# A change to a kernel

A Trainium2 kernel in raw Bass. Each change is traced through the code before it is run; then its result is given, and at the end why.

## The inputs

From the reference program:

~~~python
D_MODEL = 1024
BATCH = 1
SEQ = 256
DEPTH = 2
GRID_W = 64
CTX_LEN = 256
N_MIXERS = 2
N_HEADS = 16
N_KV_HEADS = 4
HEAD_DIM = 64
GROUP = N_HEADS // N_KV_HEADS
Q_WIDTH = N_HEADS * HEAD_DIM
KV_WIDTH = N_KV_HEADS * HEAD_DIM
WINDOW = 128
BLOCK = 128
SPAN = BLOCK + 2 * WINDOW
ROPE_BASE = 10000.0
AXIS_DIM = HEAD_DIM // 2
FOURIER_GROUPS = 4
FOURIER_GROUP_CH = D_MODEL // FOURIER_GROUPS
D_FF = 2816
N_MOD = 9
LN_EPS = 1e-5
ALPHA = (2.0 * DEPTH) ** 0.25
BETA = (8.0 * DEPTH) ** -0.25
NEG_INF = -1e30
N_ATTN_LAYERS = (DEPTH + N_MIXERS - 1) // N_MIXERS
N_FOURIER_LAYERS = (DEPTH + N_MIXERS - 2) // N_MIXERS
CHUNK = GRID_W
N_EVEN = (DEPTH + 1) // 2
N_ODD = DEPTH // 2
EPS = 1e-6
GDN_HEADS = 4
GDN_DK = 128
GDN_DV = 128
GDN_QK = GDN_HEADS * GDN_DK
GDN_V = GDN_HEADS * GDN_DV
SHORT_CONV = 3
GLA_HEADS = 4
GLA_DK = 64
GLA_DV = 128
GLA_QK = GLA_HEADS * GLA_DK
GLA_V = GLA_HEADS * GLA_DV
GLA_GATE_RANK = 16
GLA_GATE_TAU = 16.0
AB_WIDTH = sum(AB_SIZES)
HY_ORDER = 2
def setup_inputs(seed=0):
    out = dict(first_inputs(seed))
    for name, value in second_inputs(seed + 1).items():
        if name != "x":
            out[name + "_2"] = value
    return out
def setup_inputs(seed=0):
    import zlib
    import numpy as np
    out = dict(_drawn_inputs(seed))
    spreads = {}
    factors = {'mod_b': 3.771,
     'attn_bqkv': 8.0,
     'attn_sink': 8.0,
     'c_ctx_2': 3.108,
     'norm1_w_2': 7.355,
     'norm2_w_2': 7.185,
     'gdn_norm_w_2': 8.0,
     'gla_gate_b_2': 8.0,
     'gla_norm_w_2': 8.0,
     'hy_pos_b1_2': 8.0,
     'hy_pos_b2_2': 8.0,
     'hy_pos_b3_2': 7.248,
     'hy_freq_2': 8.0,
     'final_norm_w_2': 2.817}
    for name, (base, spread) in spreads.items():
        noise = np.random.default_rng([zlib.crc32(name.encode()), seed]).standard_normal(out[name].shape)
        drawn = base * np.exp(spread * noise) if base else spread * noise
        out[name] = jnp.asarray(drawn.astype(out[name].dtype))
    for name, factor in factors.items():
        out[name] = (out[name] * factor).astype(out[name].dtype)
    return out
~~~

## The kernel

This version passes the check below. Parts that the changes do not touch are left out, as marked.

~~~python
import math
import numpy as np
import concourse.bass as bass
from concourse import mybir
from contextlib import ExitStack, contextmanager
F32 = mybir.dt.float32
F32R = mybir.dt.float32r
U32 = mybir.dt.uint32
ALU = mybir.AluOpType
ACT = mybir.ActivationFunctionType
AX = mybir.AxisListType
P = 128
D = 1024
DT = D // P
T = 256
TT = T // P
# ... lines 17 to 22 left out
LN_EPS, RMS_EPS = 1e-5, 1e-6
ALPHA = 4.0 ** 0.25
NEG = -1e30
CK = 64
class Counter:
    def __init__(self, sem):
        self.sem, self.base, self.pending = sem, 0, 0
    def advance(self, n):
        self.base += n
class Steps:
    def __init__(self, eng, counter):
        self.eng, self.counter, self.n = eng, counter, 0
# ... lines 35 to 38 left out
    def end(self):
        self.counter.pending += self.n
class Core:
    def __init__(self, nc, ctx, weights, plan):
        self.nc, self.ctx, self.weights = nc, ctx, weights
        self.counters = {}
        self.plan = plan
        self.at = 0
# ... lines 47 to 53 left out
        self.ps = [ctx.enter_context(nc.psum_tensor(f"bank{b}", [P, 512], F32)) for b in range(8)]
    def sb(self, name, shape, dt=F32):
        return self.ctx.enter_context(self.nc.sbuf_tensor(name, shape, dt))
    def counter(self, name):
        if name not in self.counters:
            self.counters[name] = Counter(self.ctx.enter_context(self.nc.semaphore(name)))
        return self.counters[name]
    @contextmanager
    def block(self):
        with self.nc.Block() as block:
            yield block
        for s in self.counters.values():
            s.base, s.pending = s.base + s.pending, 0
    def acc(self, j):
        return self.ps[j // 2][:, (j % 2) * T:(j % 2) * T + T]
    def load(self, sp, i, slot):
        if self.last_in[slot] is not None:
            sp.wait_ge(self.used.sem, self.last_in[slot] + 1)
        sp.dma_start(self.wbuf[:, slot, :], self.weights[i, :, :]).then_inc(self.loaded[slot].sem, 16)
        self.last_in[slot] = i
        self.loads[slot] += 1
# ... lines 75 to 108 left out
def ffn(core, h, f, m=0):
    nc, used = core.nc, core.used
    wsplit, hs, hids, sg, tmp, side = f["wsplit"], f["hs"], f["hids"], f["sg"], f["tmp"], f["side"]
# ... lines 112 to 123 left out
    with core.block() as block:
        @block.sync
        def _(sp):
            core.load_ahead(sp)
# ... lines 128 to 170 left out
        def _(act):
            for k in range(DT):
                nc.scalar.copy(hs[:, 0, k, :], h[:, k, :]).then_inc(h_hi.sem, 1)
            def hi(c, place, r=0, first=False):
# ... lines 175 to 177 left out
                nc.scalar.copy(wsplit[:, c % S, 0, :], raw).then_inc(split_hi.sem, 1)
# ... lines 179 to 199 left out
        def _(dve):
# ... lines 201 to 204 left out
            def lo(c, place, r=0):
# ... lines 206 to 209 left out
            def gate(p, par, t, freed=None):
# ... lines 211 to 217 left out
                nc.vector.tensor_copy(hids[:, par, t, 0, :], tmp[:, t, :]).then_inc(hid_hi.sem, 1)
# ... lines 219 to 243 left out
            with dve.Fori(0, rounds) as r:
                for q in range(6):
# ... lines 246 to 248 left out
                    lo(8 + q, place_dve(q), r)
# ... lines 250 to 252 left out
            lo(32, rounds * body + place_dve(0))
            gate(PAIRS - 1, 0, 1, mbase + 3 * (PAIRS - 1) - 1)
            modulation_products(10 * m, rounds * body + place_dve(0) + 1)
    split_hi.advance(3 * PAIRS), multiplied.advance(3 * PAIRS)
    h_hi.advance(DT), h_split.advance(DT)
    for x in (silu_ready, gated, hid_hi, hid_ready):
# ... lines 259 to 290 stand in the diff
            last = core.nc.tensor.matmul(out, w[:, k * 2 * P + j * P:k * 2 * P + j * P + P], h[:, k, :],
                                         start=(k == 0), stop=(k == DT - 1))
    return last
def linear(core, h, name="linear"):
    nc, used = core.nc, core.used
    with core.block() as block:
        @block.sync
        def _(sp):
            core.load_ahead(sp)
        @block.tensor
        def _(pe):
            for c in range(4):
                w = core.chunk(pe, c)
                linear_tiles(core, pe, w, h, [core.acc(2 * c), core.acc(2 * c + 1)]).then_inc(used.sem, 1)
    core.stage_done()
def modulation(core, cpad, bias, mod, first, nch, partial):
    nc, used = core.nc, core.used
    parts_ready, turned = core.counter("mod_partial_copied"), core.counter("mod_turned")
    finished = core.counter("mod_finished")
    with core.block() as block:
        @block.sync
        def _(sp):
            core.load_ahead(sp)
        @block.tensor
        def _(pe):
            def turn(n):
# ... lines 317 to 321 left out
                last.then_inc(turned.sem, 1)
            for n in range(nch):
# ... lines 324 to 326 left out
                for k in range(DT):
                    g = k % 4
                    last = nc.tensor.matmul(core.ps[4 + n % 2][32 * g:32 * g + 32, 0:2 * P], cpad[:, k, :],
                                            w[:, k * 2 * P:(k + 1) * 2 * P], start=(k < 4), stop=(k >= 4),
                                            tile_position=(0, 32 * g))
# ... lines 332 to 336 left out
        def _(act):
            for n in range(nch):
                act.wait_ge(used.sem, used.base + n + 1)
                if n >= 2:
                    act.wait_ge(turned.sem, turned.base + n - 1)
                nc.scalar.copy(partial[:, n % 2, :], core.ps[4 + n % 2][:, 0:2 * P]).then_inc(parts_ready.sem, 1)
        @block.vector
        def _(dve):
            dve.wait_ge(turned.sem, turned.base + nch)
            at = slice(2 * first, 2 * (first + nch))
            nc.vector.tensor_tensor(mod[:, at, :], core.ps[7][:, 0:4 * nch].rearrange("p (m i) -> p m i", i=2),
                                    bias[:, at].unsqueeze(2).broadcast_to([P, 2 * nch, 2]),
                                    ALU.add).then_inc(finished.sem, 1)
    parts_ready.advance(nch), turned.advance(nch), finished.advance(1)
    core.stage_done()
def layer_norm(core, x, gate, g, b, y_modulation, h, diff, sq, rstd):
# ... lines 353 to 357 left out
    with core.block() as block:
        @block.tensor
        def _(pe):
            for j in range(DT):
                pe.wait_ge(mixed.sem, mixed.base + j + 1)
                last = nc.tensor.matmul(mean, core.ones_mean[:, :], x[:, j, :], start=(j == 0), stop=(j == DT - 1))
            last.then_inc(mean_done.sem, 1)
            for j in range(DT):
                pe.wait_ge(sq_done.sem, sq_done.base + j + 1)
                last = nc.tensor.matmul(var, core.ones_mean[:, :], sq[:, j, :], start=(j == 0), stop=(j == DT - 1))
            last.then_inc(var_done.sem, 1)
        def modulate(dve, j):
            scale, shift = y_modulation
            dve.wait_ge(x_done.sem, x_done.base + j + 1)
            nc.vector.tensor_scalar(h[:, j, :], x[:, j, :], scale[:, j:j + 1], shift[:, j:j + 1],
                                    ALU.mult, ALU.add).then_inc(h_done.sem, 1)
        @block.vector
        def _(dve):
            for j in range(DT):
                nc.vector.scalar_tensor_tensor(x[:, j, :], core.acc(j), gate[:, j:j + 1], x[:, j, :],
                                               ALU.mult, ALU.add).then_inc(mixed.sem, 1)
# ... lines 379 to 382 left out
            nc.vector.reciprocal(rstd[:, :], rstd[:, :]).then_inc(rstd_done.sem, 1)
# ... lines 384 to 391 left out
        def _(act):
# ... lines 393 to 396 left out
            nc.scalar.activation(rstd[:, :], var, ACT.Sqrt, bias=core.ln_eps).then_inc(rstd_done.sem, 1)
            for j in range(DT):
                act.wait_ge(unit_done.sem, unit_done.base + j + 1)
                nc.scalar.activation(x[:, j, :], diff[:, j, :], ACT.Identity, scale=g[:, j:j + 1],
                                     bias=b[:, j:j + 1]).then_inc(x_done.sem, 1)
# ... lines 402 to 405 left out
def rms_norm(core, x, gate, scale, shift, h, sq, rstd):
# ... lines 407 to 410 left out
    with core.block() as block:
        @block.tensor
        def _(pe):
            for j in range(DT):
                pe.wait_ge(sq_done.sem, sq_done.base + j + 1)
                last = nc.tensor.matmul(ms, core.ones_mean[:, :], sq[:, j, :], start=(j == 0), stop=(j == DT - 1))
            last.then_inc(var_done.sem, 1)
        @block.vector
        def _(dve):
            if gate is not None:
                for j in range(DT):
                    nc.vector.scalar_tensor_tensor(x[:, j, :], core.acc(j), gate[:, j:j + 1], x[:, j, :],
                                                   ALU.mult, ALU.add).then_inc(mixed.sem, 1)
            dve.wait_ge(rstd_done.sem, rstd_done.base + 1)
            nc.vector.reciprocal(rstd[:, :], rstd[:, :]).then_inc(rstd_done.sem, 1)
# ... lines 426 to 429 left out
        def _(act):
# ... lines 431 to 435 left out
            nc.scalar.activation(rstd[:, :], ms, ACT.Sqrt, bias=core.rms_eps).then_inc(rstd_done.sem, 1)
            for j in range(DT):
                act.wait_ge(unit_done.sem, unit_done.base + j + 1)
                nc.scalar.activation(h[:, j, :], sq[:, j, :], ACT.Identity, scale=scale[:, j:j + 1],
                                     bias=0.0 if shift is None else shift[:, j:j + 1]).then_inc(h_done.sem, 1)
# ... lines 441 to 444 left out
def attention(core, h, hc, out, a):
    nc, used = core.nc, core.used
    q, kk, v, tmp = a["q"], a["k"], a["v"], a["tmp"]
    bq, bk = core.col("bq"), core.col("bk")
    projected, biased = core.counter("attn_projected"), core.counter("attn_biased")
    turned, roped = core.counter("attn_rotated"), core.counter("attn_roped")
    with core.block() as block:
        @block.sync
        def _(sp):
            core.load_ahead(sp)
# ... lines 455 to 471 left out
        def _(dve):
# ... lines 473 to 478 left out
            for s in range(2):
                for t in range(2):
                    nc.vector.tensor_scalar(kk[:, s, t, :], core.ps[4 + s][:, t * T:t * T + T], bk[:, t:t + 1],
                                            None, ALU.add).then_inc(biased.sem, 1)
            dve.wait_ge(used.sem, used.base + 6)
            for s in range(2):
                for t in range(TT):
                    nc.vector.tensor_tensor(v[:, s, t, :], core.ps[6 + s][:, t * T:t * T + T], a["bv"][:, :],
                                            ALU.add).then_inc(biased.sem, 1)
    core.stage_done()
    biased.advance(DT + 8)
    with core.block() as block:
        pairs = [q[:, 2 * t:2 * t + 2, :] for t in range(DT // 2)] + [kk[:, 0, :, :]]
        flat = lambda x: x.rearrange("p a t -> p (a t)")
        @block.tensor
        def _(pe):
            for n, x in enumerate(pairs):
                nc.tensor.matmul(core.ps[n][:, :], a["swap"][:, :], flat(x), start=True, stop=True)\
                    .then_inc(turned.sem, 1)
        @block.vector
        def _(dve):
            step = Steps(dve, roped)
            both = lambda x: x.unsqueeze(1).broadcast_to([P, 2, T])
            for n, x in enumerate(pairs):
                dve.wait_ge(turned.sem, turned.base + n + 1)
                step(nc.vector.tensor_tensor(tmp[:, :, :], core.ps[n][:, :].rearrange("p (a t) -> p a t", a=2),
                                             both(a["sin"]), ALU.mult))
                step(nc.vector.tensor_tensor(x, x, both(a["cos"]), ALU.mult))
                step(nc.vector.tensor_tensor(x, x, tmp[:, :, :], ALU.add))
            step.end()
    turned.advance(len(pairs))
    scores_ready, masked, max_ready = core.counter("attn_scores"), core.counter("attn_masked"), core.counter("attn_max")
    exp_done, p_ready, p_turned = core.counter("attn_exp"), core.counter("attn_p_ready"), core.counter("attn_p_turned")
    pt_ready, pv_done, o_copied = core.counter("attn_pt_ready"), core.counter("attn_pv_done"), core.counter("attn_o_copied")
    dsteps = core.counter("attn_dve_steps")
    sm, pt, st = a["sm"], a["pt"], a["stat"]
    units = [(t, e, b) for t in range(DT) for e in range(2) for b in range(TT)]
    N = len(units)
    with core.block() as block:
        @block.tensor
        def _(pe):
            def scores(u):
                t, e, b = units[u]
                lo = 64 * e
                if u >= 2:
                    pe.wait_ge(masked.sem, masked.base + u - 1)
                for s in range(2):
# ... lines 526 to 544 stand in the diff
                for c in range(4):
                    last = nc.tensor.matmul(core.ps[4 + t % 2][64 * e:64 * e + 64, b * P:b * P + P],
# ... lines 547 to 552 stand in the diff
            def top(u):
# ... lines 554 to 577 stand in the diff
        def _(act):
            def copy_out(t):
                act.wait_ge(pv_done.sem, pv_done.base + 4 * t + 4)
                nc.scalar.copy(out[:, t, :], core.ps[4 + t % 2][:, 0:T]).then_inc(o_copied.sem, 1)
            def turn_back(u):
                act.wait_ge(p_turned.sem, p_turned.base + u + 1)
                if u >= 2:
                    act.wait_ge(pv_done.sem, pv_done.base + u - 1)
                nc.scalar.copy(pt[:, u % 2, :], core.ps[2 + u % 2][:, :]).then_inc(pt_ready.sem, 1)
            for u in range(N):
# ... lines 588 to 597 stand in the diff
                        copy_out((u - 1) // 4 - 1)
            turn_back(N - 1)
            copy_out(DT - 2), copy_out(DT - 1)
    for s in (scores_ready, masked, max_ready, exp_done, p_ready, p_turned, pt_ready, pv_done):
        s.advance(N)
    o_copied.advance(DT)
def fourier(core, h, out, cs, uv):
# ... lines 605 to 607 left out
    G = D // 256
# ... lines 609 to 639 left out
        def _(act):
            for n in range(2 * G):
                g, t = n // 2, n % 2
                act.wait_ge(uv_ready.sem, uv_ready.base + n + 1)
                if g >= 2:
                    act.wait_ge(f_ready.sem, f_ready.base + g - 1)
                nc.scalar.copy(uv[:, g % 2, t, :, :].rearrange("p a n -> p (a n)"), core.ps[2 * (g % 2) + t][:, :])\
                    .then_inc(uv_copied.sem, 1)
        @block.vector
        def _(dve):
            for g in range(G):
                dve.wait_ge(f_ready.sem, f_ready.base + g + 1)
                nc.vector.tensor_copy(out[:, 2 * g:2 * g + 2, :].rearrange("p m t -> p (m t)"),
                                      core.ps[4 + g % 2][:, :]).then_inc(f_copied.sem, 1)
    uv_ready.advance(2 * G), uv_copied.advance(2 * G), f_ready.advance(G), f_copied.advance(G)
NG = 4
TK = 2 * TT
def ab_project(core, h, hc, b):
    nc, used = core.nc, core.used
    raw, qkv = b["raw"], b["qkv"]
    copied, conv, small, convd = (core.counter(n) for n in ("ab_copied", "ab_conv_steps", "ab_small_ready", "ab_conv_done"))
    padded, smalls = core.counter("ab_padded"), core.counter("ab_small_copied")
    with core.block() as block:
        @block.sync
        def _(sp):
            core.load_ahead(sp)
        @block.tensor
        def _(pe):
            def free(n):
                if n >= 8:
                    pe.wait_ge(copied.sem, copied.base + n - 7)
            n = 0
            for c in range(14):
                w = core.chunk(pe, c)
                if c in (10, 11):
                    for src in (hc, h):
# ... lines 676 to 680 left out
                        last.then_inc(used.sem if src is h else small.sem, 1)
                        n += 1
                else:
                    for src in ((hc, h) if c in (0, 1, 2, 3, 9) else (h,)):
                        free(n)
                        last = linear_tiles(core, pe, w, src, [core.ps[n % 8][:, 0:T], core.ps[n % 8][:, T:2 * T]])
                        last.then_inc(used.sem if src is h else small.sem, 1)
# ... lines 688 to 709 left out
        def _(act):
            for n, (c, src, nctx) in enumerate(order):
# ... lines 712 to 717 left out
                nc.scalar.copy(destination(c, src), core.ps[n % 8][:, :].rearrange("p (a t) -> p a t", a=2))\
                    .then_inc(copied.sem, 1)
# ... lines 720 to 723 left out
        def _(dve):
# ... lines 725 to 730 left out
            for i in range(20):
                c, src = (i // 2, 0) if i < 8 else ((4 + (i - 8) // 2, 1) if i < 12 else ((i - 12) // 2, 1))
                tile = i + 4 if i < 8 else i - 8
                dve.wait_ge(copied.sem, copied.base + n_of[(c, src)] + 1)
# ... lines 735 to 829 left out
        def _(act):
            for n, i in enumerate(tiles):
                nc.scalar.activation(b["sq12"][:, n, :], qkv[:, i, :], ACT.Square).then_inc(sq_d.sem, 1)
            for n, i in enumerate(tiles):
                act.wait_ge(sum_d.sem, sum_d.base + n // 2 + 1)
                query = 8 <= i < 12
                nc.scalar.activation(b["sq12"][:, n, :], core.ps[n // 2][:, (n % 2) * T:(n % 2) * T + T], ACT.Sqrt,
                                     scale=float(P) if query else 1.0, bias=core.q_eps if query else core.rms_eps)\
                    .then_inc(norm_d.sem, 1)
        @block.tensor
        def _(pe):
            for n in range(12):
                pe.wait_ge(sq_d.sem, sq_d.base + n + 1)
                last = nc.tensor.matmul(core.ps[n // 2][:, (n % 2) * T:(n % 2) * T + T], core.ones[:, :],
                                        b["sq12"][:, n, :], start=True, stop=True)
                if n % 2:
                    last.then_inc(sum_d.sem, 1)
        @block.vector
        def _(dve):
            step = Steps(dve, scaled)
            for n, i in enumerate(tiles):
                dve.wait_ge(norm_d.sem, norm_d.base + n + 1)
                step(nc.vector.reciprocal(b["sq12"][:, n, :], b["sq12"][:, n, :]))
                step(nc.vector.tensor_tensor(qkv[:, i, :], qkv[:, i, :], b["sq12"][:, n, :], ALU.mult))
            step.end()
    sq_d.advance(12), sum_d.advance(6), norm_d.advance(12)
def turn_tiles(core, pairs):
    nc = core.nc
    ready, copied = core.counter("tiles_turned"), core.counter("tiles_copied")
    with core.block() as block:
        @block.tensor
        def _(pe):
            for n, (ins, out) in enumerate(pairs):
                if n >= 4:
                    pe.wait_ge(copied.sem, copied.base + n - 3)
                for c, x in enumerate(ins):
                    last = nc.tensor.transpose(core.ps[n % 4][:, c * P:c * P + P], x, core.ident[:, :])
                last.then_inc(ready.sem, 1)
        @block.scalar
        def _(act):
            for n, (ins, out) in enumerate(pairs):
                act.wait_ge(ready.sem, ready.base + n + 1)
                nc.scalar.copy(out, core.ps[n % 4][:, :]).then_inc(copied.sem, 1)
# ... lines 873 to 881 left out
        def _(act):
            step = Steps(act, a_s)
            step(nc.scalar.activation(b["bg"][:, :, :], gc[:, 0, :, :], ACT.Exp))
            act.wait_ge(d_s.sem, d_s.base + 2)
            step(nc.scalar.activation(b["ed"][:, :, :], b["ed"][:, :, :], ACT.Exp))
            step.end()
        @block.vector
        def _(dve):
            step = Steps(dve, d_s)
            step(nc.vector.tensor_scalar(b["ngc"][:, :, :], gc[:, 0, :, :], -1.0, None, ALU.mult))
            step(nc.vector.tensor_tensor(b["ed"][:, :, :], gc[:, 1, :, :], gc[:, 0, :, :], ALU.subtract))
            dve.wait_ge(a_s.sem, a_s.base + 1)
            step(nc.vector.tensor_tensor(b["bg"][:, :, :], b["bg"][:, :, :], b["beta"][:, :, :], ALU.mult))
            step.end()
def gdn_tile(core, b, n):
    nc = core.nc
    g, beta, gc, rows, qkv = b["g"], b["beta"], b["gc"], b["rows"], b["qkv"]
# ... lines 899 to 905 left out
    jobs = [("l", d) for d in range(2)] + ([("a", d) for d in range(2)] if latent else [])
    with core.block() as block:
# ... lines 908 to 921 left out
        def _(act):
# ... lines 923 to 934 left out
            for m, (kind, d) in enumerate(jobs):
                act.wait_ge(ex_s.sem, ex_s.base + m + 1)
                src = gc[:, 0, :, :] if kind == "l" else b["ngc"][:, :, :]
                for h in range(NG):
                    last = nc.scalar.activation(b["dd"][:, m % 2, h, :], b["dd"][:, m % 2, h, :], ACT.Exp,
                                                bias=src[:, n, 4 * d + h:4 * d + h + 1])
                last.then_inc(dd_s.sem, 1)
        @block.vector
        def _(dve):
            def exponent(m):
# ... lines 945 to 949 left out
                mask = b["masks"][:, d, 0 if kind == "l" else 1, :].unsqueeze(1).broadcast_to([P, NG, P])
                nc.vector.tensor_tensor(b["dd"][:, m % 2, :, :], mask, rows[:, 4 * d:4 * d + 4, :],
                                        ALU.subtract if kind == "l" else ALU.add).then_inc(ex_s.sem, 1)
# ... lines 953 to 981 left out
def gdn_solve(core, b, tile):
# ... lines 983 to 986 left out
    sg = [{k: core.counter(f"{k}_{d}") for k in names} for d in range(2)]
    own = [core.counter(f"gdn_solve_dve_{d}") for d in range(2)]
    hs = [slice(i * P, i * P + P) for i in range(NG)]
    with core.block() as block:
# ... lines 991 to 1056 left out
        def _(dve):
            steps = [Steps(dve, own[d]) for d in range(2)]
            def mask(n, lv, d, out):
# ... lines 1060 to 1092 left out
def gdn_scan(core, b):
# ... lines 1094 to 1102 left out
    with core.block() as block:
        @block.tensor
        def _(pe):
            pe.wait_ge(z_s.sem, z_s.base + 1)
            for i in range(8):
                for d in range(2):
                    n, half = chunk_tile(order[d][i])
                    lo = CK * half
# ... lines 1111 to 1117 left out
                for d in range(2):
                    n, half = chunk_tile(order[d][i])
                    lo = CK * half
# ... lines 1121 to 1145 left out
        def _(dve):
            nc.vector.memset(s[:, :, :], 0.0).then_inc(z_s.sem, 1)
            dve.wait_ge(z_s.sem, z_s.base + 1)
            for i in range(8):
                for d in range(2):
                    n, half = chunk_tile(order[d][i])
                    lo = CK * half
# ... lines 1153 to 1155 left out
                    nc.vector.tensor_tensor(u[lo:lo + CK, d, :],
                                            b["u0"][lo:lo + CK, n, 4 * d:4 * d + 4, :].rearrange("p h t -> p (h t)"),
                                            core.ps[d][lo:lo + CK, :], ALU.subtract).then_inc(u_s[d].sem, 1)
# ... lines 1159 to 1176 left out
def gla_prepare(core, b):
# ... lines 1178 to 1182 left out
    with core.block() as block:
        @block.vector
        def _(dve):
# ... lines 1186 to 1192 left out
            for i in range(4):
                d, t = i // 2, i % 2
                end, mid = (CK - 1, CK // 2) if d == 0 else (0, CK // 2 - 1)
# ... lines 1196 to 1214 left out
        def _(act):
            step = Steps(act, a_s)
            act.wait_ge(d_s.sem, d_s.base + 4)
            for i in range(4):
                end = CK - 1 if i // 2 == 0 else 0
# ... lines 1220 to 1231 left out
        def _(pe):
            for i in range(4):
                for n in range(2):
                    for e in range(2):
                        last = nc.tensor.matmul(core.ps[2 * i + e][:, n * P:n * P + P],
                                                b["kr"][64 * e:64 * e + 64, i, n * P:n * P + P],
                                                b["qr"][64 * e:64 * e + 64, i, n * P:n * P + P], start=True, stop=True)
                last.then_inc(p_s.sem, 1)
# ... lines 1240 to 1250 left out
def gla_scan(core, b):
# ... lines 1252 to 1260 left out
    with core.block() as block:
        @block.tensor
        def _(pe):
# ... lines 1264 to 1273 left out
            for i in range(8):
                for d in range(2):
                    n, half = chunk_tile(order[d][i])
                    lo = CK * half
# ... lines 1278 to 1304 left out
def ab_merge(core, src, z, gain, sq):
    nc = core.nc
    squared, summed = core.counter("merge_squared"), core.counter("merge_sums")
    act_done, steps = core.counter("merge_act_done"), core.counter("merge_dve_steps")
    with core.block() as block:
        @block.scalar
        def _(act):
# ... lines 1312 to 1315 left out
            for h in range(NG):
                act.wait_ge(summed.sem, summed.base + h // 2 + 1)
                nc.scalar.activation(sq[:, h, :], core.ps[h // 2][:, (h % 2) * T:(h % 2) * T + T], ACT.Sqrt,
                                     scale=1.0 / P, bias=core.rms_eps).then_inc(act_done.sem, 1)
        @block.tensor
        def _(pe):
            for h in range(NG):
                pe.wait_ge(squared.sem, squared.base + h + 1)
                last = nc.tensor.matmul(core.ps[h // 2][:, (h % 2) * T:(h % 2) * T + T], core.ones[:, :], sq[:, h, :],
                                        start=True, stop=True)
                if h % 2:
                    last.then_inc(summed.sem, 1)
# ... lines 1328 to 1338 left out
def hyena_project(core, h, b):
    nc, used = core.nc, core.used
    raw, u = b["raw"], b["u"]
    copied, padded, steps = core.counter("hy_copied"), core.counter("hy_padded"), core.counter("hy_conv_steps")
    with core.block() as block:
        @block.sync
        def _(sp):
            core.load_ahead(sp)
        @block.tensor
        def _(pe):
            for c in range(12):
                w = core.chunk(pe, c)
                if c >= 8:
                    pe.wait_ge(copied.sem, copied.base + c - 7)
                linear_tiles(core, pe, w, h, [core.ps[c % 8][:, 0:T], core.ps[c % 8][:, T:2 * T]])\
                    .then_inc(used.sem, 1)
        @block.scalar
        def _(act):
            act.wait_ge(padded.sem, padded.base + 1)
            for c in range(12):
                act.wait_ge(used.sem, used.base + c + 1)
                nc.scalar.copy(raw[:, 2 * c:2 * c + 2, 1:T + 1], core.ps[c % 8][:, :].rearrange("p (a t) -> p a t", a=2))\
                    .then_inc(copied.sem, 1)
        @block.vector
        def _(dve):
# ... lines 1364 to 1368 left out
            for i in range(24):
                dve.wait_ge(copied.sem, copied.base + i // 2 + 1)
# ... lines 1371 to 1387 left out
        def _(pe):
            for i in range(3):
                lhs, rhs = ((b["hy_w1"], Z), (b["hy_w2"], hid), (b["hy_w3"], hid))[i]
                if i:
                    pe.wait_ge(a_s.sem, a_s.base + i)
                nc.tensor.matmul(core.ps[0][0:64, 0:T], lhs[:, :], rhs[:, :], start=True, stop=True).then_inc(p_s.sem, 1)
# ... lines 1394 to 1408 left out
        def _(act):
            for i in range(3):
                act.wait_ge(d_s.sem, d_s.base + 6 * (i + 1))
                nc.scalar.activation(hid[:, :], t1[:, :], ACT.Sin).then_inc(a_s.sem, 1)
    p_s.advance(3), a_s.advance(3)
def hyena_conv(core, b, n, z, gate, skip):
# ... lines 1415 to 1418 left out
    with core.block() as block:
        jobs = [(t, half) for t in range(TT) for half in range(2)]
        @block.tensor
        def _(pe):
            for m, (t, half) in enumerate(jobs):
                for dr in range(2):
                    at = (dr * 2 + n) * D + half * 512
                    last = nc.tensor.matmul(core.ps[2 * m + dr][:, :], b["hidden"][:, t * P:t * P + P],
                                            b["hy_filt"][:, at:at + 512], start=True, stop=True)
                last.then_inc(f_s.sem, 1)
# ... lines 1429 to 1447 left out
    with core.block() as block:
# ... lines 1449 to 1486 left out
        def _(act):
            m = 0
            for half in range(2):
                sl = slice(half * 512, half * 512 + 512)
                for f in range(2):
                    for ri in range(2):
                        act.wait_ge(kr_s.sem, kr_s.base + m + 1)
                        nc.scalar.copy(ks[:, f, ri, sl], core.ps[m % 4][:, :]).then_inc(kc_s.sem, 1)
                        m += 1
# ... lines 1496 to 1526 left out
COL_AT, NCOL = {}, 0
# ... lines 1528 to 1530 left out
def load(core, pairs, first=False):
    done = core.counter("inputs_loaded")
    with core.block() as block:
        @block.sync
        def _(sp):
            for dst, src in pairs:
                sp.dma_start(dst, src).then_inc(done.sem, 16)
            if first:
                core.load_first(sp, 0, 0)
            sp.wait_ge(done.sem, done.base + 16 * len(pairs))
    done.advance(16 * len(pairs))
SIDE = {0: (2, [(0, c) for c in range(20, 36)] + [(1, c) for c in range(6)]),
# ... lines 1543 to 1548 left out
def program(nc, a, out, until=99):
    with ExitStack() as ctx:
        core = Core(nc, ctx, a["weights"], PLAN)
        x = core.sb("x", [P, DT, T])
        cols = core.sb("cols", [P, NCOL])
        core.col = lambda name: cols[:, COL_AT[name][0]:COL_AT[name][0] + COL_AT[name][1]]
        mods = [core.sb(f"mod_{i}", [P, 72 if i < 2 else 48, 2]) for i in range(4)]
# ... lines 1556 to 1562 stand in the diff
        cpads = core.sb("silu_c", [P, 2, DT, 32])
        top = [0]
        space = {}
        @contextmanager
        def phase(name, size, splits):
            with ExitStack() as scope:
                get = lambda n, shape, dt: scope.enter_context(nc.sbuf_tensor(f"{name}_{n}", shape, dt))
                space["arena"], space["size"] = get("arena", [P, size], F32), size
                if splits:
                    space["splits"] = dict(wsplit=get("weights_split", [P, 3, 2, CH], F32R),
                                           hs=get("h_split", [P, 2, DT, T], F32R),
                                           hids=get("hidden_split", [P, 2, 2, 2, T], F32R))
                top[0] = 0
                yield
        def carve(*shape, parts=P):
            n = int(np.prod(shape))
            v = space["arena"][0:parts, top[0]:top[0] + n]
            top[0] += n
            assert top[0] <= space["size"], top[0]
# ... lines 1582 to 1587 left out
            return v
        def emit(v):
            done = core.counter("output_stored")
            with core.block() as block:
                @block.sync
# ... lines 1593 to 1600 stand in the diff
            with core.block() as block:
                @block.vector
                def _(dve):
                    nc.vector.memset(cpads[:, :, :, :], 0.0).then_inc(ready.sem, 1)
                @block.scalar
                def _(act):
                    act.wait_ge(ready.sem, ready.base + 1)
                    for i, name in enumerate(("c", "c_ctx", "c_2", "c_ctx_2")):
                        nc.scalar.activation(cpads[:, i // 2, :, i % 2], core.col(name), ACT.Silu).then_inc(ready.sem, 1)
            ready.advance(5)
        def vec(i, j, s=0):
            return mods[i][:, j * DT:(j + 1) * DT, s]
# ... lines 1613 to 1615 left out
                def _(dve):
                    step = Steps(dve, dsteps)
                    for o, i, op, other in ops:
                        if isinstance(other, float):
                            step(nc.vector.tensor_scalar(o, i, other, None, op))
                        else:
                            step(nc.vector.tensor_tensor(o, i, other, op))
                    step.end()
        D8 = lambda k: der[:, k * DT:(k + 1) * DT]
        def modulate(src, dst, scale, shift):
            m = core.counter("modulated")
            with core.block() as block:
                @block.vector
                def _(dve):
                    for j in range(DT):
                        nc.vector.tensor_scalar(dst[:, j, :], src[:, j, :], scale[:, j:j + 1], shift[:, j:j + 1],
                                                ALU.mult, ALU.add).then_inc(m.sem, 1)
            m.advance(DT)
        ln = lambda i, j: (core.col("ln_g")[:, (3 * i + j) * DT:(3 * i + j + 1) * DT],
                           core.col("ln_b")[:, (3 * i + j) * DT:(3 * i + j + 1) * DT])
        def modulation_of(i, first, n, base):
            top[0] = base
            partial = carve(2, 2 * P)
            modulation(core, cpads[:, i // 2, :, :], core.col(f"mod_b{i}"), mods[i], first, n, partial)
        def feed_forward(h, base, stage=None):
            top[0] = base
            f = dict(space["splits"], sg=carve(2, 2, T), tmp=carve(2, T), side=None)
            m, jobs = SIDE.get(stage, (0, []))
            if m:
                f["silu"] = cpads[:, jobs[0][0] // 2, :, 0]
                start = top[0]
                f["side"] = carve(PAIRS * m, 2 * P)
# ... lines 1648 to 1654 stand in the diff
                ops = {0: (D8(0), vec(i, 1, s), ALU.add, 1.0), 1: (D8(1), vec(i, 4, s), ALU.add, 1.0),
                       3: (D8(3), vec(i, 2, s), ALU.mult, 0.5 / ALPHA), 4: (D8(4), vec(i, 5, s), ALU.mult, 1.0 / ALPHA)}
                if 2 in which:
                    ops |= {2: (D8(2), vec(i, 7, s), ALU.add, 1.0), 5: (D8(5), vec(i, 8, s), ALU.mult, 0.5 / ALPHA)}
# ... lines 1659 to 1668 stand in the diff
            layer_norm(core, cx, D8(3), *ln(0, 0), (D8(1), vec(0, 3, 1)), hc, diff, sq, rstd)
            derive(scales(0, 0, range(6)))
            modulate(x, h, D8(0), vec(0, 0))
            diff, sq, rstd = feed_forward(h, base, 1)
            layer_norm(core, x, D8(3), *ln(0, 0), (D8(1), vec(0, 3)), h, diff, sq, rstd)
# ... lines 1674 to 1681 stand in the diff
                        (at["swap"], a["swap"]), (at["bv"], a["bv"]), (at["sink"], a["sink"])])
            attention(core, h, hc, o, at)
            modulation_of(2, 0, 8, base)
            linear(core, o)
            top[0] = base
            layer_norm(core, x, D8(4), *ln(0, 1), (D8(2), vec(0, 6)), h, carve(DT, T), carve(DT, T), carve(T))
            diff, sq, rstd = feed_forward(h, base, 2)
            derive([(D8(6), vec(1, 1), ALU.add, 1.0)])
# ... lines 1690 to 1695 left out
            top[0] = base
            cs, uv, fo = carve(2, 3, T), carve(2, TT, 2, T), carve(DT, T)
            load(core, [(cs, a["dft"])])
            fourier(core, h, fo, cs, uv)
            modulation_of(1, 28, 8, base)
            derive(scales(1, 0, (2, 5)))
            linear(core, fo)
            top[0] = base
# ... lines 1704 to 1710 stand in the diff
        def gains(i, s):
            ops = []
            for m, scale, norm in ((0, 1, "norm1"), (1, 4, "norm2"))[:2 - s]:
                n = core.col(norm)[:, (i - 2) * DT:(i - 1) * DT]
                ops += [(D8(m), vec(i, scale, s), ALU.add, 1.0), (D8(m), D8(m), ALU.mult, n)]
            return ops
        def recurrent_mixer():
            h = carve(DT, T)
            hc = carve(DT, T)
            base = top[0]
            cx = carve(DT, T)
            load(core, [(cx, a["ctx_2"])])
# ... lines 1723 to 1744 left out
                def _(dve):
                    nc.vector.memset(b["w_gate"], 0.0).then_inc(cleared.sem, 1)
# ... lines 1747 to 1849 left out
def layout(i):
# ... lines 1851 to 1856 left out
    at = np.concatenate([[0], np.cumsum(sizes)])
# ... lines 1858 to 1862 left out
    mod = [_chunks(m) for m in (*i["mod_w"], *i["mod_w_2"])]
    def with_side(ffn, stage):
        m, jobs = SIDE[stage]
# ... lines 1866 to 1880 left out
    mlp = np.zeros((P, 4), f32)
    for k, n in enumerate(("hy_pos_b1_2", "hy_pos_b2_2", "hy_pos_b3_2", "hy_freq_2")):
        mlp[:64, k] = i[n][0]
    cols = {"c": i["c"], "c_ctx": i["c_ctx"], "c_2": i["c_2"], "c_ctx_2": i["c_ctx_2"], "mod_b0": i["mod_b"][0],
            "mod_b1": i["mod_b"][1], "mod_b2": i["mod_b_2"][0], "mod_b3": i["mod_b_2"][1], "ln_g": i["ln_g"],
            "ln_b": i["ln_b"], "norm1": i["norm1_w_2"], "norm2": i["norm2_w_2"], "final": i["final_norm_w_2"],
            "bq": bqkv[:1024][perm], "bk": bqkv[1024:1280], "ab_conv": i["ab_conv_w_2"][0],
            "gdn_norm_w": i["gdn_norm_w_2"], "gla_norm_w": i["gla_norm_w_2"], "gla_gate_b": i["gla_gate_b_2"][0],
            "hy_conv": i["hy_conv_w_2"][0], "hy_skip": i["hy_skip_2"][0]}
    a["cols"] = np.concatenate([mlp if n == "hy_mlp" else _features(cols[n]) for n, _ in COLS], 1)
    assert a["cols"].shape == (P, NCOL)
# ... lines 1892 to 1899 stand in the diff
    qpos, kpos = np.arange(T)[:, None], np.arange(T)[None, :]
    mask = np.zeros((T, 2 * T), f32)
    mask[:, :T] = np.where(np.abs(qpos - kpos) <= 128, 0, NEG)
    a["mask"] = _tiles(mask)
    inv = 10000.0 ** (-np.arange(0, 32, 2) / 32)
    pos = np.arange(T)
    ang = np.concatenate([(pos // 64)[:, None] * inv, (pos % 64)[:, None] * inv], -1)
    rope = np.zeros((P, 2, T), f32)
    swap = np.zeros((P, P), f32)
# ... lines 1909 to 1930 left out
        block = (r // (2 * s) == c // (2 * s)) & (r // s != c // s)
# ... lines 1932 to 1965 left out
~~~

## The check

Each version is built for the chip and then run in the instruction-level simulator with its race detector on. The run must end, and the outputs must be finite and agree with the reference within bounds. A version can fail by a data race, a semaphore race, a deadlock, NaN or inf, wrong values, a read of memory that it has not written, or a refusal by the build. The simulator fills memory that was never written with NaN and refuses most reads of bytes that still belong to an earlier tile.

## Change 1, to the kernel above

~~~diff
--- before.py
+++ after.py
@@ -259,32 +259,44 @@
         x.advance(2 * PAIRS)
     side_steps.advance(PAIRS * m * (DT - 1))
     core.stage_done()
-def side_columns(core, side, jobs):
+def side_columns(core, side, jobs, rows):
     nc = core.nc
-    summed, added = core.counter("side_summed"), core.counter("side_added")
-    with core.block() as block:
-        @block.tensor
-        def _(pe):
-            for n in range(len(jobs)):
-                for t in range(2):
-                    last = nc.tensor.matmul(core.ps[7][:, 2 * n + t:2 * n + t + 1], side[:, n, t * P:t * P + P],
-                                            core.ones[:, 0:1], start=True, stop=True)
+    summed, copied = core.counter("side_summed"), core.counter("side_rows_copied")
+    turned, added = core.counter("side_turned"), core.counter("side_added")
+    G = -(-len(jobs) // 4)
+    with core.block() as block:
+        @block.tensor
+        def _(pe):
+            for r in range(G):
+                for g in range(4):
+                    n = min(G * g + r, len(jobs) - 1)
+                    last = nc.tensor.matmul(core.ps[7][32 * g:32 * g + 32, 0:2 * P], core.unit_row(r), side[:, n, :],
+                                            start=(r == 0), stop=(r == G - 1), tile_position=(0, 32 * g))
             last.then_inc(summed.sem, 1)
-        @block.vector
-        def _(dve):
-            dve.wait_ge(summed.sem, summed.base + 1)
+            pe.wait_ge(copied.sem, copied.base + 1)
+            for t in range(2):
+                last = nc.tensor.transpose(core.ps[6][:, t * P:t * P + P], rows[:, t * P:t * P + P], core.ident[:, :])
+            last.then_inc(turned.sem, 1)
+        @block.scalar
+        def _(act):
+            act.wait_ge(summed.sem, summed.base + 1)
+            nc.scalar.copy(rows, core.ps[7][:, 0:2 * P]).then_inc(copied.sem, 1)
+        @block.vector
+        def _(dve):
+            dve.wait_ge(turned.sem, turned.base + 1)
             n = 0
             while n < len(jobs):
                 mod, bias, tile = jobs[n]
                 end = n
-                while end < len(jobs) and jobs[end][0] is mod and jobs[end][2] == tile + 2 * (end - n):
+                while end < min(len(jobs), G * (n // G + 1)) and jobs[end][0] is mod and jobs[end][2] == tile + 2 * (end - n):
                     end += 1
-                w = 2 * (end - n)
-                nc.vector.tensor_tensor(mod[:, tile:tile + w, 0], core.ps[7][:, 2 * n:2 * n + w],
-                                        bias[:, tile:tile + w], ALU.add).then_inc(added.sem, 1)
+                w, at = end - n, 32 * (n // G) + n % G
+                pairs = lambda v: v[:, tile:tile + 2 * w].rearrange("p (n t) -> p n t", t=2)
+                nc.vector.tensor_tensor(pairs(mod[:, :, 0]), core.ps[6][:, 0:2 * P].rearrange("p (t c) -> p c t", t=2)
+                                        [:, at:at + w, :], pairs(bias), ALU.add).then_inc(added.sem, 1)
                 added.pending += 1
                 n = end
-    summed.advance(1)
+    summed.advance(1), copied.advance(1), turned.advance(1)
 def linear_tiles(core, pe, w, h, outs):
     for j, out in enumerate(outs):
         for k in range(DT):
@@ -526,19 +538,9 @@
                     last = nc.tensor.matmul(core.ps[u % 2][:, s * T:s * T + T], q[lo:lo + 64, t, b * P:b * P + P],
                                             kk[lo:lo + 64, s, t // 4, :], start=True, stop=True)
                 last.then_inc(scores_ready.sem, 1)
-            scores(0), scores(1)
-            for u in range(N):
+            def values(u):
                 t, e, b = units[u]
                 head = 2 * (t // 4) + e
-                pe.wait_ge(p_ready.sem, p_ready.base + u + 1)
-                if u >= 2:
-                    pe.wait_ge(pt_ready.sem, pt_ready.base + u - 1)
-                for c in range(4):
-                    last = nc.tensor.transpose(core.ps[2 + u % 2][:, c * P:c * P + P], sm[:, u % 2, c * P:c * P + P],
-                                               core.ident[:, :])
-                last.then_inc(p_turned.sem, 1)
-                if u + 2 < N:
-                    scores(u + 2)
                 pe.wait_ge(pt_ready.sem, pt_ready.base + u + 1)
                 if u % 4 == 0 and t >= 2:
                     pe.wait_ge(o_copied.sem, o_copied.base + t - 1)
@@ -547,6 +549,20 @@
                                             v[:, c // 2, c % 2, head * HD:head * HD + HD],
                                             pt[:, u % 2, c * P:c * P + P], start=(c == 0), stop=(c == 3))
                 last.then_inc(pv_done.sem, 1)
+            scores(0), scores(1)
+            for u in range(N):
+                pe.wait_ge(p_ready.sem, p_ready.base + u + 1)
+                if u >= 2:
+                    pe.wait_ge(pt_ready.sem, pt_ready.base + u - 1)
+                for c in range(4):
+                    last = nc.tensor.transpose(core.ps[2 + u % 2][:, c * P:c * P + P], sm[:, u % 3, c * P:c * P + P],
+                                               core.ident[:, :])
+                last.then_inc(p_turned.sem, 1)
+                if u + 2 < N:
+                    scores(u + 2)
+                if u >= 1:
+                    values(u - 1)
+            values(N - 1)
         @block.vector
         def _(dve):
             step = Steps(dve, dsteps)
@@ -554,24 +570,24 @@
                 t, e, b = units[u]
                 head = 8 * (t // 4) + 4 * e + t % 4
                 dve.wait_ge(scores_ready.sem, scores_ready.base + u + 1)
-                if u >= 2:
-                    dve.wait_ge(p_turned.sem, p_turned.base + u - 1)
-                nc.vector.tensor_tensor(sm[:, u % 2, :], core.ps[u % 2][:, :], a["mask"][:, b, :], ALU.add)\
+                if u >= 3:
+                    dve.wait_ge(p_turned.sem, p_turned.base + u - 2)
+                nc.vector.tensor_tensor(sm[:, u % 3, :], core.ps[u % 2][:, :], a["mask"][:, b, :], ALU.add)\
                     .then_inc(masked.sem, 1)
                 dve.wait_ge(masked.sem, masked.base + u + 1)
-                step(nc.vector.tensor_reduce(st[:, u % 2, 0:1], sm[:, u % 2, :], AX.X, ALU.max))
-                nc.vector.tensor_scalar(st[:, u % 2, 1:2], st[:, u % 2, 0:1], a["sink"][:, head:head + 1], -1.0,
+                step(nc.vector.tensor_reduce(st[:, u % 3, 0:1], sm[:, u % 3, :], AX.X, ALU.max))
+                nc.vector.tensor_scalar(st[:, u % 3, 1:2], st[:, u % 3, 0:1], a["sink"][:, head:head + 1], -1.0,
                                         ALU.max, ALU.mult).then_inc(max_ready.sem, 1)
             def normalize(u):
                 dve.wait_ge(exp_done.sem, exp_done.base + u + 1)
-                step(nc.vector.tensor_tensor(st[:, u % 2, 4:5], st[:, u % 2, 2:3], st[:, u % 2, 3:4], ALU.add))
-                step(nc.vector.reciprocal(st[:, u % 2, 5:6], st[:, u % 2, 4:5]))
-                nc.vector.tensor_scalar(sm[:, u % 2, :], sm[:, u % 2, :], st[:, u % 2, 5:6], None, ALU.mult)\
+                step(nc.vector.tensor_tensor(st[:, u % 3, 4:5], st[:, u % 3, 2:3], st[:, u % 3, 3:4], ALU.add))
+                step(nc.vector.reciprocal(st[:, u % 3, 5:6], st[:, u % 3, 4:5]))
+                nc.vector.tensor_scalar(sm[:, u % 3, :], sm[:, u % 3, :], st[:, u % 3, 5:6], None, ALU.mult)\
                     .then_inc(p_ready.sem, 1)
-            top(0)
+            top(0), top(1)
             for u in range(N):
-                if u + 1 < N:
-                    top(u + 1)
+                if u + 2 < N:
+                    top(u + 2)
                 normalize(u)
             step.end()
         @block.scalar
@@ -588,10 +604,10 @@
                 t, e, b = units[u]
                 head = 8 * (t // 4) + 4 * e + t % 4
                 act.wait_ge(max_ready.sem, max_ready.base + u + 1)
-                nc.scalar.activation(sm[:, u % 2, :], sm[:, u % 2, :], ACT.Exp, bias=st[:, u % 2, 1:2],
-                                     accum_out=st[:, u % 2, 2:3])
-                nc.scalar.activation(st[:, u % 2, 3:4], a["sink"][:, head:head + 1], ACT.Exp,
-                                     bias=st[:, u % 2, 1:2]).then_inc(exp_done.sem, 1)
+                nc.scalar.activation(sm[:, u % 3, :], sm[:, u % 3, :], ACT.Exp, bias=st[:, u % 3, 1:2],
+                                     accum_out=st[:, u % 3, 2:3])
+                nc.scalar.activation(st[:, u % 3, 3:4], a["sink"][:, head:head + 1], ACT.Exp,
+                                     bias=st[:, u % 3, 1:2]).then_inc(exp_done.sem, 1)
                 if u >= 1:
                     turn_back(u - 1)
                     if (u - 1) % 4 == 3 and u >= 8:
@@ -1556,7 +1572,8 @@
         der = core.sb("derived", [P, 160])
         consts = core.sb("consts", [P, 3, P])
         core.ident, core.ones_mean, core.ones = (consts[:, i, :] for i in range(3))
-        selector = core.sb("selector", [P, 5])
+        selector = core.sb("selector", [P, 5 + 63])
+        core.unit_row = lambda r: selector[:, 5 + 31 - r:5 + 63 - r]
         core.selector = selector[:, 0:2]
         core.ln_eps, core.rms_eps, core.q_eps = (selector[:, i:i + 1] for i in (2, 3, 4))
         core.one = consts[:, 2, 0:1]
@@ -1593,8 +1610,6 @@
                 def _(sp):
                     sp.dma_start(out, v[:, :, :]).then_inc(done.sem, 16)
                     sp.wait_ge(done.sem, 16)
-        load(core, [(cols[:, :], a["cols"]), (selector[:, :], a["selector"]), (consts[:, :, :], a["consts"]),
-                    (x[:, :, :], a["x"])], first=True)
         ready = core.counter("cpad_ready")
         dsteps = core.counter("derived_steps")
         def prepare():
@@ -1648,7 +1663,7 @@
                 top[0] = start
             ffn(core, h, f, m)
             if m:
-                side_columns(core, f["side"], [(mods[i], core.col(f"mod_b{i}"), 2 * c) for i, c in jobs])
+                side_columns(core, f["side"], [(mods[i], core.col(f"mod_b{i}"), 2 * c) for i, c in jobs], f["sg"][:, 0, 0, :])
             return carve(DT, T), carve(DT, T), carve(T)
         def first_block():
             def scales(i, s, which):
@@ -1659,10 +1674,11 @@
                 return [ops[w] for w in which]
             h, hc = carve(DT, T), carve(DT, T)
             base = top[0]
+            cx = space["arena"][:, space["size"] - DT * T:].rearrange("p (j t) -> p j t", j=DT)
+            load(core, [(cols[:, :], a["cols"]), (selector[:, :], a["selector"]), (consts[:, :, :], a["consts"]),
+                        (cx, a["ctx"]), (x[:, :, :], a["x"])], first=True)
             prepare()
             modulation_of(0, 0, 20, base)
-            cx = space["arena"][:, space["size"] - DT * T:].rearrange("p (j t) -> p j t", j=DT)
-            load(core, [(cx, a["ctx"])])
             derive(scales(0, 1, (0, 1, 3)))
             modulate(cx, h, D8(0), vec(0, 0, 1))
             diff, sq, rstd = feed_forward(h, base, 0)
@@ -1674,8 +1690,8 @@
             if until == 1:
                 return emit(h)
             top[0] = base
-            at = dict(q=carve(DT, T), k=carve(2, 2, T), v=carve(2, TT, T), tmp=carve(2, T), sm=carve(2, 2 * T),
-                      pt=carve(2, 2 * T), stat=carve(2, 8), mask=carve(TT, 2 * T), cos=carve(T), sin=carve(T),
+            at = dict(q=carve(DT, T), k=carve(2, 2, T), v=carve(2, TT, T), tmp=carve(2, T), sm=carve(3, 2 * T),
+                      pt=carve(2, 2 * T), stat=carve(3, 8), mask=carve(TT, 2 * T), cos=carve(T), sin=carve(T),
                       swap=carve(P), bv=carve(T), sink=carve(NH))
             o = carve(DT, T)
             load(core, [(at["mask"], a["mask"]), (at["cos"], a["rope"][:, 0, :]), (at["sin"], a["rope"][:, 1, :]),
@@ -1704,7 +1720,7 @@
             layer_norm(core, x, D8(4), *ln(1, 1), (D8(2), vec(1, 6)), h, carve(DT, T), carve(DT, T), carve(T))
             diff, sq, rstd = feed_forward(h, base)
             layer_norm(core, x, D8(5), *ln(1, 2), None, h, diff, sq, rstd)
-        with phase("first", 14800, True):
+        with phase("first", 15272, True):
             first_block()
             if until <= 4:
                 return None if until < 4 else emit(x)
@@ -1892,8 +1908,9 @@
     for n, src in (("x", i["x"][0]), ("ctx", i["ctx"][0]), ("ctx_2", i["ctx_2"][0])):
         a[n] = _tiles(src.T)
     a["consts"] = np.ascontiguousarray(np.stack([np.eye(P), np.full((P, P), 1 / D), np.ones((P, P))], 1).astype(f32))
-    sel = np.zeros((P, 5), f32)
-    sel[:, 2:] = LN_EPS / ALPHA ** 2, RMS_EPS, P * RMS_EPS
+    sel = np.zeros((P, 5 + 63), f32)
+    sel[:, 5 + 31] = 1
+    sel[:, 2:5] = LN_EPS / ALPHA ** 2, RMS_EPS, P * RMS_EPS
     for g in range(4):
         sel[32 * g, 0] = sel[32 * g + 1, 1] = 1
     a["selector"] = sel
~~~

### Trace

1. The hunks, in order.
   - `side_columns`: unit-row matmuls into `core.ps[7]`, a ScalarE copy to `rows`, two transposes into `core.ps[6]`, strided bias adds; counters `copied` and `turned` are new.
   - Attention PE: `values(u)` is split out and runs one unit late; `sm` is indexed by `u % 3`.
   - Attention DVE: `top` runs two units ahead; `sm` and `st` have three slots, and the `p_turned` wait changes.
   - Attention ACT: `u % 3` indices.
   - `selector` widens from 5 to 68 columns, with `unit_row`.
   - The initial `load` moves into `first_block`, with `cx` added.
   - `feed_forward` passes `f["sg"][:, 0, 0, :]`.
   - `sm` and `stat` are carved with three slots; the arena goes from 14800 to 15272.
   - `layout` fills the selector.

2. Does `unit_row(r)` pick the right row? It slices columns 36-r to 68-r, 32 wide, and the host sets column 36 to 1. The one therefore sits at local column r. With 22 jobs in stage 0, G = 6. For r=0 the jobs are 0, 6, 12, 18. For r=3 they are 3, 9, 15, 21. For r=5 they are 5, 11, 17 and min(23, 21) = 21, a harmless duplicate in row 101. Each matmul writes 32 partitions x 256 columns of `ps[7]`, so all 128 partitions are written before the copy.

3. Do the four interleaved groups clear one another's bits? Each has `start=(r == 0)` in its own 32-partition quadrant. The Trainium skill's PSUM page states that the clear covers bank x written quadrants, so groups in different quadrants are independent. Within a quadrant, r=1 to 5 add zeros to the other rows. This closes.

4. Are the handoffs ordered? `summed` is on the last matmul, and the TensorE page says matmuls complete in program order. ACT waits for `summed.base + 1` and writes `rows`; PE waits for `copied.base + 1` before transposing; DVE waits for `turned.base + 1`. Each counter advances by 1. `rows` is a [128, 256] piece of `sg`, carved before `start`, so `side` does not overlap it.

5. Are the transposed columns addressed correctly? Job n is at row 32*(n // G) + n % G. Job 0 gives 0, job 7 gives 33 and job 21 gives 99. A run is capped at `G * (n // G + 1)`, so it stays in one quadrant. The view "p c t" [:, at:at+w, :] has shape [P, w, 2], as do both `pairs` operands. Only one tensor input is in PSUM. The values match the old columns.

6. Does the moved load leave a first read unwritten? `cols`, `selector`, `consts`, `cx` and `x` are loaded before `prepare()`, with a wait of 16*5 = 80. The removed position is followed by definitions in the printed lines. `cx` starts at 15272-2048 = 13224. The modulation partial takes 4096 to 4608, and stage 0's `side` takes 5632 to 11264. Nothing overlaps `cx`.

7. Does the attention arena fit? From base 4096: q 2048, k 1024, v 1024, tmp 512, sm 1536, pt 1024, stat 24, mask 1024, cos 256, sin 256, swap 128, bv 256, sink 16, o 2048. The sum is 11176, and 4096 + 11176 = 15272, exactly the new size. The whole SBUF total cannot be formed, because `wbuf` and NCOL are among the left-out lines; growth is 1888 + 252 bytes.

8. Slot reuse in `sm`: `top(3)` writes slot 0 after `p_turned >= 2`, so T(0) and T(1) have finished. That covers unit 0, which used the slot, so the wait is stronger than needed. `st` slot 0 is last read by `normalize(0)`, whose completion `top(3)`'s `p_turned` wait also covers, since PE waits for `p_ready >= 1` before T(0). ACT's use of it is covered by `exp_done`. No overwrite is found here.

9. Is `pt` safe with late `values`? ACT's `turn_back(2)` waits for `pv_done >= 1`, so V(0) is complete before `pt` slot 0 is rewritten. PE's order is T(1), S(3), V(0), T(2), so V(0) precedes the transposes that `turn_back(2)` needs. For `o_copied`, V(8) needs 1, supplied by `copy_out(0)` in ACT's u=8 trip; its own wait is `pv_done >= 4`, and `turn_back(7)` before it waits for `p_turned >= 8` and `pv_done >= 6`, which T(7) and V(5) supply before V(8) on PE. Taken alone, the PE/ACT pair has no cycle.

10. Does the DVE lead of two fit the PE lead? PE issues `scores(0), scores(1)`, and each `scores` ends in one `last.then_inc(scores_ready.sem, 1)`. In trip u=0 it waits for `p_ready.base + u + 1`, that is 1. Only after T(0) does it reach `scores(u + 2)`, which is `scores(2)`.

11. DVE by hand: `top(0), top(1)` wait for `scores_ready` at 1 and 2, both met. The loop's u=0 then runs `top(u + 2)`, that is `top(2)`, before `normalize(0)`. Its first line is `dve.wait_ge(scores_ready.sem, scores_ready.base + u + 1)`, a wait for 3. `scores_ready` stands at 2.

12. Can anything else supply the third increment? `scores_ready` is incremented only in `scores`, and `scores(2)` lies behind PE's wait for `p_ready >= 1`. `p_ready` is incremented only in `normalize`, and `normalize(0)` lies behind the blocked `top(2)` in DVE's stream. ACT performs Exp for units 0 and 1, and its `turn_back(0)` then waits for `p_turned >= 1`, which T(0) would supply. ACT gives no escape. The old code had `top(1)` before `normalize(0)`, needing only `scores(1)`, already issued.

13. A middle trip would have the same cycle: at u=16, `top(18)` needs `scores(18)`, behind T(16), which needs `normalize(16)`. The last trips u=30 and 31 skip `top`, but they are never reached.

14. Weighing: the side-column path, the moved load and the arena all close on the printed lines. The attention block is reached after stages 0 and 1. There, PE waits on DVE and DVE on PE on every schedule, at the first unit, before any output. No earlier certain fault was found. The forecast is a deadlock: `top(2)` waiting for `scores_ready` 3 against PE waiting for `p_ready` 1.

Verdict before the run: it deadlocks (chance of passing: 2 in 100).

### Result

The version deadlocked.

~~~text
DeadlockException: Deadlock detected!
simulate(): machine quiescent with 54 timeline(s) still parked — deadlock:
  core 0 I-4116: parked on SemWait { wait: SyncWait { sync_type: semaphore, id: 144, ant_name: Some("attn_p_ready"), wait_mode: sem_ge_imm, wait_value: Some(1), wait_reg: None }, receive_overhead_ns: 29 }
  core 0 I-4576: parked on SemWait { wait: SyncWait { sync_type: semaphore, id: 140, ant_name: Some("attn_scores"), wait_mode: sem_ge_imm, wait_value: Some(3), wait_reg: None }, receive_overhead_ns: 7 }
~~~

## Trying a fix

Steps 10 to 12 found it: I-4576 is DVE's `top(2)` wait, `attn_scores` 3; I-4116 is PE's T(0) wait, `attn_p_ready` 1. `scores(2)` must precede that PE wait. Raising PE's lead to three keeps the two-unit `top` lead, which swapping `top` and `normalize` would shorten.

~~~diff
--- before.py
+++ after.py
@@ -550,5 +550,5 @@
                                             pt[:, u % 2, c * P:c * P + P], start=(c == 0), stop=(c == 3))
                 last.then_inc(pv_done.sem, 1)
-            scores(0), scores(1)
+            scores(0), scores(1), scores(2)
             for u in range(N):
                 pe.wait_ge(p_ready.sem, p_ready.base + u + 1)
@@ -559,6 +559,6 @@
                                                core.ident[:, :])
                 last.then_inc(p_turned.sem, 1)
-                if u + 2 < N:
-                    scores(u + 2)
+                if u + 3 < N:
+                    scores(u + 3)
                 if u >= 1:
                     values(u - 1)
~~~

`scores(2)` needs only `masked` 1, from `top(0)`. Afterwards `scores(u + 3)` needs `top(u + 1)`, which precedes `normalize(u - 1)`, so both banks are free in time. `top(u + 2)` finds its scores from PE trip u - 1, and its `p_turned` wait of u from T(u - 1). Counts stay at N, and no storage is added. The remaining risk is a fault in later, unreached stages or in the left-out lines. Chance of passing: 90 in 100.

The patched version passed the check.

The run confirms that the wait cycle is gone and that the values hold; it was not made on a chip. The patch cures the fault with one earlier `scores` unit and gives up none of the change. Two banks still serve, so `scores(u + 3)` waits for `top(u + 1)`. The forecast's "from PE trip u - 1" is false at u=0: `top(2)` takes its scores from the prologue. Its "`p_turned` wait of u from T(u - 1)" does not hold at u=0 either: `top(2)` has no `p_turned` wait, since that wait begins with `top(3)`.

## Why change 1 failed

The deciding rule comes from the code: each stream executes its waits in order, and no third engine increments either semaphore. Before the change, `top(u + 1)` preceded `normalize(u)`, and `scores(1)` stood in the PE's prologue, which protected these lines. The cycle does not depend on timing, so a chip would hang too (not run); the Trainium skill's page on debugging hangs lists an unsatisfiable set of semaphore waits as a cause.

The trace in hindsight. The forecast was right, for the real cause; steps 10 to 12 decided it. Step 8 is false: "`top(3)` writes slot 0 after `p_turned >= 2`, so T(0) and T(1) have finished" and "stronger than needed". The wait is `p_turned.base + u - 2`, which for u=3 is 1; it proves T(0) alone, which is exactly what slot 0 needs. The conclusion of step 8 stands. The arena sum in step 7 recounts to 11176 and 15272. The patched version keeps the side-column code, the moved load and the three slots, which settles those doubts for the check. The total SBUF space rested on left-out lines, and the build accepted it.

To carry over. When a consumer is made to run one unit further ahead, count how many producer units are issued before the producer's first wait on that consumer's later result. Where that count is smaller than the number of units that the consumer takes before it gives the result, either the prologue and the loop lead of the producer must grow or the consumer must give the result sooner.
